# A change to a kernel

A Trainium2 kernel in raw Bass. Each change is traced through the code before it is run; then its result is given, and at the end why.

## The inputs

From the reference program:

~~~python
D_MODEL = 1024
BATCH = 1
SEQ = 256
DEPTH = 2
MEM_LEN = 256
BRANCH_WIDTH = D_MODEL // 2
N_BRANCH = 4
RWKV_HEAD_DIM = 64
RWKV_HEADS = BRANCH_WIDTH // RWKV_HEAD_DIM
RWKV_LORA = 64
RWKV_GN_EPS = 64e-5
MLA_NOPE = 64
MLA_ROPE = 32
MLA_V = 64
MLA_HEADS = BRANCH_WIDTH // MLA_V
MLA_Q_LORA = 3 * D_MODEL // 8
MLA_KV_LORA = D_MODEL // 4
ROPE_THETA = 10000.0
Q_BLOCK = 128
CONV_KERNEL = 31
XATTN_HEADS = 4
XATTN_HEAD_DIM = BRANCH_WIDTH // XATTN_HEADS
DEEPNORM_ALPHA = (2.0 * DEPTH) ** 0.25
DEEPNORM_BETA = (8.0 * DEPTH) ** -0.25
LN_EPS = 1e-5
RMS_EPS = 1e-6
MASK_VALUE = -1e30
RWKV_SHIFT_COLS = 3 * BRANCH_WIDTH + 2 * RWKV_LORA
SPLIT_SIZES = (
    RWKV_SHIFT_COLS, BRANCH_WIDTH,
    MLA_Q_LORA, MLA_KV_LORA, MLA_ROPE, BRANCH_WIDTH,
    2 * BRANCH_WIDTH, BRANCH_WIDTH,
    BRANCH_WIDTH, BRANCH_WIDTH,
    N_BRANCH * D_MODEL,
)
SPLIT_POINTS = tuple(int(s) for s in np.cumsum(SPLIT_SIZES)[:-1])
IN_COLS = int(sum(SPLIT_SIZES))
CTX_LEN = 256
def setup_inputs(seed=0):
    out = dict(first_inputs(seed))
    for name, value in second_inputs(seed + 1).items():
        if name != "x":
            out[name + "_2"] = value
    return out
def setup_inputs(seed=0):
    import zlib
    import numpy as np
    out = dict(_drawn_inputs(seed))
    spreads = {}
    factors = {'mem': 6.805,
     'b_gate': 8.0,
     'rwkv_w2': 8.0,
     'rwkv_a0': 8.0,
     'rwkv_a2': 2.935,
     'rwkv_k_k': 8.0,
     'rwkv_k_a': 8.0,
     'rwkv_lnx_g': 8.0,
     'rwkv_lnx_b': 8.0,
     'mla_q_norm': 8.0,
     'mla_w_uq': 4.362,
     'mla_kv_norm': 8.0,
     'mla_w_ukv': 3.08,
     'conv_b': 8.0,
     'conv_ln_g': 8.0,
     'conv_ln_b': 8.0,
     'xattn_w_mem_kv': 6.552,
     'b_mod_2': 2.957,
     'g_pre_2': 8.0,
     'g_post_2': 8.0,
     'na_rpb_2': 8.0,
     'swa_sink_2': 8.0}
    for name, (base, spread) in spreads.items():
        noise = np.random.default_rng([zlib.crc32(name.encode()), seed]).standard_normal(out[name].shape)
        drawn = base * np.exp(spread * noise) if base else spread * noise
        out[name] = __import__('jax').numpy.asarray(drawn.astype(out[name].dtype))
    for name, factor in factors.items():
        out[name] = (out[name] * factor).astype(out[name].dtype)
    return out
~~~

## The kernel

This version passes the check below. Parts that the changes do not touch are left out, as marked.

~~~python
import math
from contextlib import ExitStack
import numpy as np
import concourse.bass as bass
from concourse import mybir
F32 = mybir.dt.float32
F32R = mybir.dt.float32r
I32 = mybir.dt.int32
ALU = mybir.AluOpType
ACT = mybir.ActivationFunctionType
AX = mybir.AxisListType
P = 128
D = 1024
KD = D // P
T = 256
NT = T // P
DEPTH = 2
W = 512
KW = W // P
# ... lines 20 to 22 left out
PAN = 2048
RING = 4
PANELS1 = 96
MODS = 18
PAIRS = MODS // 2
MERGE_ORDER = (4, 5, 2, 3, 6, 7, 0, 1)
PANEL, USE, TURNS = {}, {}, [0, 0]
# ... lines 30 to 34 left out
        USE[name] = (bank, TURNS[bank])
        TURNS[bank] += 1
def stream_of_a_layer():
    at = [0]
    def one(name):
        turn(at[0], name)
        at[0] = 1 - at[0]
# ... lines 42 to 62 left out
        at[0] = 1 - at[0]
# ... lines 64 to 137 left out
NCON = _at
# ... lines 139 to 176 left out
def first_model(nc, io, x_tok, mod, early, out=None):
    with ExitStack() as ctx:
        def sb(name, shape, dt=F32):
            return ctx.enter_context(nc.sbuf_tensor("m1_" + name, shape, dt))
        con = early["con"]
        ring = sb("ring", [P, RING, PAN])
        hT = sb("hT", [P, N_UNITS, T])
        with ExitStack() as place:
            xF = place.enter_context(nc.sbuf_tensor("m1_xF", [P, KD, T], F32))
        xT = sb("xT", [P, KD, T], F32R)
# ... lines 187 to 193 stand in the diff
        sinb = sb("sinb", [P, T])
# ... lines 195 to 205 stand in the diff
        def units(at, n):
            return wk(at, n).rearrange("p (u t) -> p u t", t=T)
        def c(name, n=P):
            return con[:, CON[name]:CON[name] + n]
        def v(name, i=0, rows=slice(0, P)):
            return vec[rows, VEC1[name] + i:VEC1[name] + i + 1]
# ... lines 212 to 242 left out
        def mats(at, n, step=1):
# ... lines 244 to 261 left out
        slot = [s["slot0"], s["slot1"], s["slot2"], s["slot3"]]
        pow_ps, pow_dve, pow_act = ([s[n + "0"], s[n + "1"]] for n in ("pow_ps", "pow_dve", "pow_act"))
        bank_free = [s["bank_free0"], s["bank_free1"]]
# ... lines 265 to 268 left out
        def _(sp):
# ... lines 270 to 277 left out
            sp.dma_start(ring[:, 2, :], io["panels1"][2, :, :]).then_inc(slot[2], 16)
            sp.dma_start(ring[:, 3, :], io["panels1"][3, :, :]).then_inc(slot[3], 16)
            sp.dma_start(cin[:, :, :].rearrange("p k s -> p (k s)"), io["c"]).then_inc(s["c_in"], 16)
            sp.dma_start(early["vec"][:, :], io["vec2"]).then_inc(early["loaded"], 16)
            def panels(g0, g1):
                with sp.Fori(g0, g1) as g:
                    for p in range(RING):
                        sp.wait_ge(s["panel_used"], (g - 1) * RING + p + 1)
                        sp.dma_start(ring[:, p, :], io["panels1"][bass.ds(g * RING + p, 1), :, :]
                                     .rearrange("o p n -> p (o n)")).then_inc(slot[p], 16)
            panels(1, PANELS1 // RING)
            for n in range(PANELS1, PANELS1 + RING):
                sp.wait_ge(s["panel_used"], n - RING + 1)
                if n == PANELS1:
                    sp.dma_start(ring[:, 0, 0:PAN // 2], io["panels1"][n, :, 0:PAN // 2]).then_inc(s["first_in"], 16)
                    sp.dma_start(ring[:, 0, PAN // 2:], io["panels1"][n, :, PAN // 2:]).then_inc(slot[0], 16)
# ... lines 294 to 300 stand in the diff
                sp.wait_ge(s["out_st"], 16)
        @block.gpsimd
        def _(pool):
# ... lines 304 to 306 left out
            for l in range(DEPTH):
                for c_ in range(SPLITS):
                    pool.wait_ge(s["high_in"], l * SPLITS + c_ + 1)
                    nc.gpsimd.tensor_tensor(ws[:, c_ % 3, 1, :], ring[:, PANEL[("in", c_)] % RING, :],
                                            ws[:, c_ % 3, 0, :].bitcast(F32), ALU.subtract).then_inc(s["split_in"], 1)
                pool.wait_ge(s["panel_used"], l * PANELS1 + PANEL[("in", 23)] + 1)
                nc.gpsimd.tensor_tensor(xF[:, :, :], xT[:, :, :].bitcast(F32), xT_low[:, :, :].bitcast(F32), ALU.add)\
                    .then_inc(s["xF_in"], 1)
                pool.wait_ge(s["o_done"], 4 * l + 4)
                nc.gpsimd.tensor_tensor(idle, idle, idle, ALU.add)
# ... lines 317 to 322 stand in the diff
            def transpose(out, in_):
                return nc.tensor.transpose(out, in_, ident)
            for l in range(DEPTH):
                def panel(name):
                    n = PANEL[name]
                    pe.wait_ge(slot[n % RING], (l * (PANELS1 // RING) + n // RING + 1) * 16)
                    return ring[:, n % RING, :]
                def free(name):
                    b, k = USE[name]
                    pe.wait_ge(bank_free[b], l * TURNS[b] + k + 1)
# ... lines 333 to 397 left out
                out_ = free(("mem", 0))
# ... lines 399 to 586 left out
                for i in range(NT):
# ... lines 588 to 686 left out
                    def inputs(ch):
                        rows = halves[ch]
                        for h in range(HEADS):
                            at = slice(h * 64, (h + 1) * 64)
                            out_ = A(4 + ch)[64 * (h % 2):64 * (h % 2) + 64, (h // 2) * 64:(h // 2 + 1) * 64]
# ... lines 692 to 737 left out
                for n in range(4):
                    pe.wait_ge(s["merged"], 8 * l + (7 if n < 2 else 8))
                    w = panel(("out", n)).rearrange("p (k c) -> p k c", c=D)
                    for i in range(NT):
# ... lines 742 to 744 left out
                                          w[:, k, hf * 512:(hf + 1) * 512],
                                          start=(n == 0 and k == 0), stop=(n == 3 and k == 1))
# ... lines 747 to 752 stand in the diff
            act.sem_inc(bank_free[0], 1)
            act.sem_inc(bank_free[1], 1)
# ... lines 755 to 759 left out
            for l in range(DEPTH):
                def used(name):
                    act.wait_ge(s["panel_used"], l * PANELS1 + PANEL[name] + 1)
                def mod_rows(w):
                    used(("mod", 4 * w + 3))
                    b = USE[("row", w)][0]
                    a_(mrow[:, w % 2, :], bank[:, b, :], ACT.Copy).then_inc(bank_free[b], 1)
                def mod_columns(w):
                    act.wait_ge(s["mcol_ps"], l * PAIRS + w + 1)
                    b = USE[("col", w)][0]
                    a_(mod[:, bass.ds(l * 144 + 16 * w, 16)], bank[:, b, 0:16], ACT.Copy).then_inc(bank_free[b], 1)
                def gate(q, p):
# ... lines 772 to 776 left out
                    for u in range(2):
                        at = q * 4 + p * 2 + u
                        last = a_(sgate(t)[:, 2 * p + u, :], bank[:, b, u * T:(u + 1) * T], ACT.Tanh,
                                  bias=half_b[:, at:at + 1], scale=0.5)
# ... lines 781 to 784 left out
                def high(c_):
                    n = PANEL[("in", c_)]
                    act.wait_ge(slot[n % RING], (l * (PANELS1 // RING) + n // RING + 1) * 16)
                    a_(ws[:, c_ % 3, 0, :], ring[:, n % RING, :], ACT.Copy).then_inc(s["high_in"], 1)
                for n in range(2):
                    used(("mem", n))
                    a_(kmT[:, 2 * n:2 * n + 2, :], bank[:, n, :].rearrange("p (u t) -> p u t", t=T),
                       ACT.Copy).then_inc(bank_free[n], 1)
# ... lines 793 to 795 left out
                act.dma_start(vec[:, :], io["vec1"][bass.ds(l, 1), :, :].rearrange("o p n -> p (o n)")).then_inc(s["vec_in"], 16)
                act.dma_start(lora[:, :], io["lora"][bass.ds(l, 1), :, :].rearrange("o p n -> p (o n)")).then_inc(s["vec_in"], 16)
                for n in range(4):
                    act.wait_ge(s["xT_ps"], 4 * l + n + 1)
                    i, q = n // 2, n % 2
# ... lines 801 to 806 stand in the diff
                for n in range(24):
                    if n + 2 < 24:
                        high(n + 2)
                    used(("in", n))
                    units_in = 1 if n == U_L // 2 else 2
                    a_(hT[:, 2 * n:2 * n + units_in, :], bank[:, n % 2, 0:units_in * T].rearrange("p (u t) -> p u t", t=T),
                       ACT.Copy if n < 16 else ACT.Silu).then_inc(bank_free[n % 2], 1)
# ... lines 814 to 816 left out
                    if n == 6:
                        act.drain()
                        a_(lat_sq, hT[:, U_QL:U_QL + 5, :], ACT.Square).then_inc(s["lat_sq_in"], 1)
# ... lines 820 to 851 left out
                for a in range(4):
# ... lines 853 to 855 left out
                    for h in range(nh):
# ... lines 857 to 862 left out
                        last = a_(prob[:, at], src, ACT.Exp, bias=small[:, h:h + 1], scale=sc,
                                  accum_out=small[:, 8 + h:9 + h])
# ... lines 865 to 912 left out
                for i in range(NT):
# ... lines 914 to 943 left out
                    a_(Y[:, i, :], A(3), ACT.Copy).then_inc(s["y_in"], 1)
# ... lines 945 to 947 left out
                a_(Ysq, Y[:, :, :].rearrange("p i c -> p (i c)"), ACT.Square).then_inc(s["ysq_in"], 1)
                act.wait_ge(s["ystd_req"], 2 * l + 2)
                a_(small[:, 48:64], small[:, 32:48], ACT.Sqrt, bias=eps_gn[:, :], scale=1.0 / 64).then_inc(s["ystd_in"], 1)
# ... lines 951 to 953 left out
                for k in range(KW):
                    last = a_(brT[:, k, :], A(4 + k // 2)[:, (k % 2) * T:(k % 2 + 1) * T], ACT.Identity,
                              bias=v("lnx_b", k), scale=v("lnx_g", k))
                last.then_inc(s["yaff_in"], 1)
                gate(1, 1)
# ... lines 959 to 964 stand in the diff
        def _(dve):
# ... lines 966 to 971 left out
            dve.sem_inc(s["layer_done"], 1)
            dve.wait_ge(s["loaded"], 32)
# ... lines 974 to 992 left out
            dve.sem_inc(s["ang_in"], 1)
            dve.wait_ge(s["trig_in"], 1)
# ... lines 995 to 1000 stand in the diff
                for n in range(4):
# ... lines 1002 to 1004 left out
                    V.tensor_tensor(xT_low[at], A(n).rearrange("p (k t) -> p k t", t=P), xT[at].bitcast(F32),
                                    ALU.subtract).then_inc(s["xT_split"], 1)
# ... lines 1007 to 1269 left out
                V.tensor_tensor(Y3, Y3, small[:, 32:48].unsqueeze(2).broadcast_to([P, 16, 64]), ALU.subtract).then_inc(s["ystd_req"], 1)
# ... lines 1271 to 1276 left out
                V.tensor_tensor(Y3, Y3, small[:, 48:64].unsqueeze(2).broadcast_to([P, 16, 64]), ALU.mult).then_inc(s["yn_in"], 1)
                dve.wait_ge(s["yaff_in"], l + 1)
                V.tensor_tensor(brT[:, 0:4, :], brT[:, 0:4, :], bv, ALU.add)
                dve.drain()
                V.tensor_tensor(brT[:, 0:4, :], brT[:, 0:4, :], hT[:, U_GR:U_GR + 4, :], ALU.mult)
                dve.drain()
# ... lines 1283 to 1288 stand in the diff
                        dve.wait_ge(s["out_ps"], l + 1)
                    else:
                        dve.wait_ge(s["panel_used"], l * PANELS1 + PANELS1)
                    for hf in range(2):
                        V.scalar_tensor_tensor(yln[:, i, hf * 512:(hf + 1) * 512], x_tok[:, i, hf * 512:(hf + 1) * 512],
# ... lines 1294 to 1330 left out
def layout_first(inp):
    panels = np.zeros((DEPTH * PANELS1, P, PAN), np.float32)
    vec = np.zeros((DEPTH, P, NVEC1), np.float32)
    lora = np.zeros((DEPTH, P, W), np.float32)
    rows = np.zeros((DEPTH, 2 * D), np.float32)
    splits = np.cumsum([1664, 512, 384, 256, 32, 512, 1024, 512, 512, 512])
    for l in range(DEPTH):
# ... lines 1338 to 1341 left out
        def place(name, panel):
# ... lines 1343 to 1377 left out
        rows[l] = np.concatenate([inp["ln_g"][l], inp["ln_b"][l]])
# ... lines 1379 to 1381 left out
def first_io(t):
    io = dict(t)
# ... lines 1384 to 1389 left out
T2 = 512
FF = 22
HS = 4
HD = 64
PANELS2 = 80
AT_W1A, AT_W2A, AT_IN, AT_V, AT_OUT, AT_W1B, AT_W2B = 0, 22, 33, 41, 43, 47, 69
F_AQ, F_BQ, F_BQS, F_FU, F_BKS, F_AK, F_BK = 0, 3, 6, 9, 11, 12, 15
# ... lines 1397 to 1400 left out
    CON2[_name] = _at
    _at += _n
# ... lines 1403 to 1408 stand in the diff
        c[:, CON2[name]:CON2[name] + a.shape[1]] = a
    p = np.arange(P)
# ... lines 1411 to 1422 left out
    scale = 1.0 / math.sqrt(T * HD)
# ... lines 1424 to 1428 left out
    col = t % 64
    start = np.clip(col - 8, 0, 48)[:, None]
    put("columns", both(np.where((col[None, :] >= start) & (col[None, :] < start + 16), 0.0, -1e30)))
    return c
def second_model(nc, io, x_tok, mod, early, out):
    with ExitStack() as ctx:
        def sb(name, shape, dt=F32):
# ... lines 1436 to 1458 stand in the diff
        v_tok = hid[:, 16 * T2:20 * T2].rearrange("p (i c) -> p i c", c=512)
        probT = y[:, 0:2, :].rearrange("p b (k q) -> p b k q", q=P)
        ab = y[:, 2:4, :].rearrange("p i (h c) -> p (i h) c", h=2)
        modv = mod[:, :].rearrange("p (l m k s) -> p l m k s", l=DEPTH, m=9, k=KD)
        eps = small[:, 60:61]
        def c(name, n=P, at=0):
            return con[:, CON2[name] + at:CON2[name] + at + n]
        def tok(i):
# ... lines 1467 to 1475 stand in the diff
                for l in range(DEPTH) for sub in range(3)]
        NEW_X = [sum(c[3] for c in SUBS[:e]) for e in range(len(SUBS) + 1)]
# ... lines 1478 to 1483 stand in the diff
        def first_panel(l, sub):
            return l * PANELS2 + (AT_W1A, AT_IN, AT_W1B)[sub]
        @block.sync
        def _(sp):
            def biases(l):
                for i in range(NT):
                    for half in range(2):
                        qr = 2 * i + half
                        for h in range(6):
                            sp.dma_start(bias[64 * half:64 * half + 64, i, h, :].rearrange("p (r c) -> p r c", r=4),
                                         io["rpb"][l, h, 7 - qr:11 - qr, :, :].rearrange("r q c -> q r c"))\
                                .then_inc(s["bias_dma"], 16)
            def panels(g0, g1):
                with sp.Fori(g0, g1) as g:
                    for p in range(2):
# ... lines 1499 to 1506 stand in the diff
                g0, g1 = ((l - 1) * PANELS2) // 2, ((l - 1) * PANELS2 + AT_OUT + 5) // 2
                panels(max(g0, 1), g1)
                sp.wait_ge(s["mx_in"], 24 * l)
                biases(l)
            panels(g1, SHARED // 2 + 1)
            for n in range(SHARED // 2 * 2 + 2, DEPTH * PANELS2):
                sp.wait_ge(s["split_in"], n - 1)
                if n - 1 > SHARED:
                    sp.wait_ge(s["split_dve"], n - 1 - SHARED)
                sp.dma_start(ring[:, n % 2, :], io["panels2"][n, :, :]).then_inc(slot[n % 2], 16)
            for i in range(NT):
                sp.wait_ge(s["x_new"], NEW_X[-1] - NT + i + 1)
                sp.dma_start(out[0, i * P:(i + 1) * P, :], x_tok[:, i, :]).then_inc(s["out_st"], 16)
            sp.wait_ge(s["out_st"], 16 * NT)
        @block.gpsimd
        def _(pool):
# ... lines 1523 to 1525 left out
            def split(p):
                nc.gpsimd.tensor_scalar(ws[:, p, 0, :], ring[:, p, :], 1.0, 0.0, ALU.mult, ALU.add)
# ... lines 1528 to 1536 stand in the diff
                nc.gpsimd.tensor_tensor(gate, gate, gate, ALU.add)
                pool.drain()
            def split_half(p):
                nc.gpsimd.tensor_scalar(ws[:, p, 0, :], ring[:, p, :], 1.0, 0.0, ALU.mult, ALU.add).then_inc(s["high_in"], 1)
                pool.drain()
                nc.gpsimd.tensor_tensor(ws[:, p, 1, 0:PAN // 2], ring[:, p, 0:PAN // 2],
                                        ws[:, p, 0, 0:PAN // 2].bitcast(F32), ALU.subtract).then_inc(s["split_in"], 1)
# ... lines 1544 to 1548 left out
            def normalised(n):
                _, i, g = ITEMS[n]
                pool.wait_ge(s["rec_in"], n + 1)
# ... lines 1552 to 1595 left out
        def _(pe):
            mm = nc.tensor.matmul
            def parts(out, w, w_low, a, a_low, start, stop):
                mm(out, w, a, start=start, stop=False)
                mm(out, w, a_low, start=False, stop=False)
# ... lines 1601 to 1610 stand in the diff
            def gate_rows():
                pe.wait_ge(s["mods_in"], 1)
                pe.wait_ge(s["aT_split"], 2 * KD)
                nc.tensor.transpose(bank[0:DEPTH * 6 * KD, 4, 0:P], gg[:, :, :, :].rearrange("p e s k -> p (e s k)"), ident)\
                    .then_inc(s["gg_ps"], 1)
            def stream_of(e, b, b0, st, units, least):
                w = ws[:, b, :, :].rearrange("p h (u k c) -> p h u k c", u=2, k=KD)
# ... lines 1618 to 1624 stand in the diff
                return last
# ... lines 1626 to 1633 stand in the diff
                if not second:
                    last.then_inc(s["used"], 1)
                split(1)
                stream_of(e, b[1], 2, 0, (0,), KD)
                if two:
                    transposed(e, 1)
                last = stream_of(e, b[1], 2, 0, (1,), KD)
                if not second:
                    last.then_inc(s["used"], 1)
                else:
                    for p in range(2):
                        stream_of(e, b[p], 2 * p, 1, (0, 1), 0).then_inc(s["used"], 1)
# ... lines 1646 to 1732 left out
            for l in range(DEPTH):
# ... lines 1734 to 1766 left out
                def fourier(st):
                    for ch in range(2):
                        out_ = bank[:, 6 + st, ch * T:(ch + 1) * T]
# ... lines 1770 to 1859 left out
        def _(act):
            a_ = nc.scalar.activation
            def square_out(e, i, last_panel):
# ... lines 1863 to 1865 left out
                else:
                    act.wait_ge(s["used"], last_panel + 1)
                a_(y[:, i, :].rearrange("p (h c) -> p h c", h=2), bank[:, 2 * i:2 * i + 2, :], ACT.Square,
                   accum_out=small[:, 8 + i:9 + i])
                act.drain()
                a_(small[:, 12 + i:13 + i], small[:, 8 + i:9 + i], ACT.Sqrt, bias=eps, scale=1.0 / D).then_inc(s["ysd_in"], 1)
            def square_in(e, i):
                if e:
                    act.wait_ge(s["x_new"], NEW_X[e - 1] + i + 1)
                a_(y[:, i, :], tok(i), ACT.Square, accum_out=small[:, i:i + 1])
# ... lines 1876 to 1890 stand in the diff
                    a_(at, at, ACT.Identity, scale=gsc[:, 3 * l + sub, kk, st:st + 1], bias=modv[:, l, 3 * sub, kk, st:st + 1])
                act.drain()
# ... lines 1893 to 1903 stand in the diff
                if ins:
                    square_in(e, 0)
                if outs > NT:
                    square_out(e - 1, 2, last_panel)
                if ins:
# ... lines 1909 to 1966 left out
            for l in range(DEPTH):
# ... lines 1968 to 1971 left out
                for n in range(8):
# ... lines 1973 to 1975 left out
                    for u in range(2):
                        unit = 2 * n + u
                        tokens = T2 if full or unit >= F_AK else T
                        last = a_(fT[:, unit, 0:tokens], bank[:, 2 * (n % 2) + u, 0:tokens], ACT.Copy,
                                  scale=0.125 if unit < F_FU else 1.0)
# ... lines 1981 to 1992 left out
                def exps(n):
# ... lines 1994 to 1999 left out
                    for h in range(2):
                        last = a_(prob[:, n % 3, h * T2:h * T2 + keys], bank[:, 2 * (n % 2) + h, 0:keys], ACT.Exp,
                                  bias=small[:, m + h:m + h + 1], accum_out=small[:, m + 4 + h:m + 5 + h])
# ... lines 2003 to 2038 left out
        def _(dve):
            V = nc.vector
# ... lines 2041 to 2063 stand in the diff
                V.reciprocal(r, r)
                dve.drain()
# ... lines 2066 to 2078 left out
                V.scalar_tensor_tensor(out, out, small[:, 12 + i:13 + i], halves(rows[:, i // 2, :]), ALU.mult, ALU.mult)
            def added(i):
# ... lines 2081 to 2106 stand in the diff
                    added(i)
                for i in range(NT if ins else 0):
# ... lines 2109 to 2111 left out
                if ins:
# ... lines 2113 to 2254 left out
def layout_second(inp):
    panels = np.zeros((DEPTH * PANELS2, P, PAN), np.float32)
    vec = np.zeros((P, NVEC2), np.float32)
    rpb = np.zeros((DEPTH, 6, 15, 64, 64), np.float32)
    for l in range(DEPTH):
# ... lines 2260 to 2279 left out
        vec[:, VEC2["b_mod"] + 72 * l:VEC2["b_mod"] + 72 * (l + 1)] = columns(inp["b_mod_2"][l])
        vec[:, VEC2["sink"] + 6 * l:VEC2["sink"] + 6 * (l + 1)] = inp["swa_sink_2"][l][None, :]
    vec[:, 0:48] = columns(inp["g_pre_2"].reshape(-1))
    vec[:, 48:96] = columns(inp["g_post_2"].reshape(-1))
# ... lines 2284 to 2295 stand in the diff
    import concourse.bacc as bacc
    from concourse.bass_utils import run_bass_kernel_spmd
# ... lines 2298 to 2301 left out
    io = {name: nc.dram_tensor("in_" + name, a.shape, mybir.dt.from_np(a.dtype), kind="ExternalInput").ap()
# ... lines 2303 to 2307 left out
~~~

## The check

Each version is built for the chip and then run in the instruction-level simulator with its race detector on. The run must end, and the outputs must be finite and agree with the reference within bounds. A version can fail by a data race, a semaphore race, a deadlock, NaN or inf, wrong values, a read of memory that it has not written, or a refusal by the build. The simulator fills memory that was never written with NaN and refuses most reads of bytes that still belong to an earlier tile.

## Change 1, to the kernel above

~~~diff
--- before.py
+++ after.py
@@ -187,7 +187,6 @@
         cin = sb("cin", [P, KD, 2])
         cact = sb("cact", [P, KD, 34])
         memT = early["mem"][:, :].rearrange("p (k t) -> p k t", t=T)
-        brT = sb("brT", [P, 4 * KW, T])
         vec = sb("vec", [P, NVEC1])
         lora = sb("lora", [P, W])
         cosb = sb("cosb", [P, T])
@@ -195,11 +194,11 @@
         small = sb("small", [P, 192])
         half_b = sb("half_b", [P, 32])
         ext = sb("ext", [P, 14, T])
-        with ExitStack() as place:
-            work = place.enter_context(nc.sbuf_tensor("m1_work", [P, 73 * T], F32))
-        ws = sb("ws", [P, 3, 2, PAN], F32R)
-        xT_low = sb("xT_low", [P, KD, T], F32R)
-        sb("work_rest", [P, 17 * T])
+        work, ws, xT_low, brT = (early[n] for n in ("work", "ws1", "xT_low", "brT"))
+        ring2, ws2, aT, aT_low, y_ctx = (early[n] for n in ("ring", "ws", "aT", "aT_low", "rows"))
+        gsc, gg, small2, vec2, s2 = (early[n] for n in ("gsc", "gg", "small", "vec", "s"))
+        ctx_tok = early["mem"][:, :].rearrange("p (i d) -> p i d", d=D)
+        modv = mod[:, :].rearrange("p (l m k s) -> p l m k s", l=DEPTH, m=9, k=KD)
         bank = ctx.enter_context(nc.psum_tensor("m1_bank", [P, 8, 512], F32))
         def wk(at, n):
             return work[:, at * T:(at + n) * T]
@@ -294,7 +293,9 @@
                 else:
                     sp.dma_start(ring[:, n % RING, :], io["panels1"][n, :, :]).then_inc(slot[n % RING], 16)
             panels(PANELS1 // RING + 1, DEPTH * PANELS1 // RING)
-            sp.dma_start(early["mem"][:, :].rearrange("p (i d) -> p i d", d=D), io["ctx"]).then_inc(early["loaded"], 16)
+            sp.wait_ge(s["y_in"], NT * DEPTH)
+            for p in range(2):
+                sp.dma_start(ring2[:, p, :], io["panels2"][p, :, :]).then_inc(s2[f"slot{p}"], 16)
             if out is not None:
                 sp.wait_ge(s["layer_done"], DEPTH + 1)
                 sp.dma_start(out[0, :, :].rearrange("(i p) d -> p i d", p=P), x_tok[:, :, :]).then_inc(s["out_st"], 16)
@@ -317,6 +318,13 @@
                 pool.drain()
                 for rows, n in ((slice(0, 64), 1), (slice(0, 64), 3), (slice(64, 128), 0), (slice(64, 128), 2)):
                     nc.gpsimd.memset(AR[rows, :, :, n, :], 0.0).then_inc(s["zeros_in"], 1)
+            pool.drain()
+            for p in range(2):
+                pool.wait_ge(s2[f"slot{p}"], 16)
+                nc.gpsimd.tensor_scalar(ws2[:, p, 0, :], ring2[:, p, :], 1.0, 0.0, ALU.mult, ALU.add)
+                pool.drain()
+                nc.gpsimd.tensor_tensor(ws2[:, p, 1, :], ring2[:, p, :], ws2[:, p, 0, :].bitcast(F32), ALU.subtract)\
+                    .then_inc(s2["split_in"], 1)
         @block.tensor
         def _(pe):
             mm = nc.tensor.matmul
@@ -747,6 +755,26 @@
                         if n == 3 and i == 0:
                             last.then_inc(s["out_ps"], 1)
                     last.then_inc(s["panel_used"], 1)
+                    if n == 1 and l == DEPTH - 1:
+                        for b in range(2):
+                            pe.wait_ge(bank_free[b], DEPTH * TURNS[b] + 1)
+                        for i in range(NT):
+                            pe.wait_ge(s2["xn_in"], i + 1)
+                            for k in range(KD):
+                                last = transpose(bank[:, k // 2, (k % 2) * T + i * P:(k % 2) * T + (i + 1) * P],
+                                                 y_ctx[:, i, k * P:(k + 1) * P])
+                                if i == NT - 1 and k % 2:
+                                    last.then_inc(s2["xn_ps"], 1)
+            pe.wait_ge(s2["split_in"], 1)
+            w = ws2[:, 0, :, :].rearrange("p h (u k c) -> p h u k c", u=2, k=KD)
+            for k in range(KD):
+                if k % (KD // 2) == 0:
+                    pe.wait_ge(s2["aT_split"], k + KD // 2)
+                for u in range(2):
+                    out_ = bank[:, u, T:2 * T]
+                    mm(out_, w[:, 0, u, k, :], aT[:, k, T:2 * T], start=(k == 0), stop=False)
+                    mm(out_, w[:, 0, u, k, :], aT_low[:, k, T:2 * T], start=False, stop=False)
+                    mm(out_, w[:, 1, u, k, :], aT[:, k, T:2 * T], start=False, stop=(k == KD - 1))
         @block.scalar
         def _(act):
             a_ = nc.scalar.activation
@@ -801,6 +829,8 @@
                     a_(xT[:, 4 * q:4 * q + 4, i * P:(i + 1) * P],
                        A(n).rearrange("p (k t) -> p k t", t=P), ACT.Copy).then_inc(s["xT_sb"], 1)
                 used(("mem", 3))
+                if l == DEPTH - 1:
+                    act.dma_start(ctx_tok, io["ctx"]).then_inc(early["loaded"], 16)
                 for n in range(2):
                     a_(vmem[:, n, :], bank[:, n, :], ACT.Copy).then_inc(bank_free[n], 1)
                 act.wait_ge(s["vec_in"], 32 * (l + 1))
@@ -959,6 +989,31 @@
                 mod_columns(8)
                 act.wait_ge(s["rw_done"], l + 1)
                 act.dma_start(ln_rows, io["ln_rows"][bass.ds(l, 1), :].partition_broadcast(P)).then_inc(s["rows_in"], 16)
+                if l == DEPTH - 1:
+                    act.wait_ge(early["loaded"], 32)
+                    act.wait_ge(s2["eps_in"], 1)
+                    for i in range(NT):
+                        a_(y_ctx[:, i, :], ctx_tok[:, i, :], ACT.Square, accum_out=small2[:, NT + i:NT + i + 1])
+                        act.drain()
+                        a_(small2[:, 4 + NT + i:5 + NT + i], small2[:, NT + i:NT + i + 1], ACT.Sqrt, bias=small2[:, 60:61],
+                           scale=1.0 / D).then_inc(s2["sd_in"], 1)
+                    for i in range(NT):
+                        act.wait_ge(s2["rn_in"], i + 1)
+                        a_(y_ctx[:, i, :], ctx_tok[:, i, :], ACT.Copy, scale=small2[:, 4 + NT + i:5 + NT + i])\
+                            .then_inc(s2["xn_in"], 1)
+                    act.wait_ge(s2["mods_in"], 1)
+                    for j0 in (0, 2):
+                        act.wait_ge(s2["xn_ps"], j0 + 2)
+                        for k in range(2):
+                            at = bank[:, j0 + 1, k * T:(k + 1) * T]
+                            unit = 2 * (j0 + 1) + k
+                            a_(at, at, ACT.Identity, scale=gsc[:, 0, unit, 1:2], bias=modv[:, 0, 0, unit, 1:2])
+                        act.drain()
+                        for j in (j0 + 1, j0):
+                            if j == j0:
+                                act.wait_ge(s2["op_in"], j0 // 2 + 1)
+                            a_(aT[:, 2 * j:2 * j + 2, T:2 * T], bank[:, j, :].rearrange("p (k t) -> p k t", t=T),
+                               ACT.Copy).then_inc(s2["aT_in"], 1)
                 act.wait_ge(s["ln_var"], l + 1)
                 a_(small[:, 70:72], small[:, 68:70], ACT.Sqrt, bias=eps_ln[:, :]).then_inc(s["ln_std"], 1)
         @block.vector
@@ -995,6 +1050,48 @@
             V.tensor_scalar(sinb[64:128, :], sinb[64:128, :], con[64:128, CON["rope_sign"]:CON["rope_sign"] + 1],
                             None, ALU.mult)
             dve.drain()
+            def context_first():
+                V.memset(small2[:, 60:61], 1e-6).then_inc(s2["eps_in"], 1)
+                dve.wait_ge(early["loaded"], 32)
+                b, k = USE[("col", PAIRS - 1)]
+                dve.wait_ge(bank_free[b], (DEPTH - 1) * TURNS[b] + k + 2)
+                m_all = mod[:, :].rearrange("p (n s) -> p n s", s=2)
+                V.tensor_tensor(m_all, m_all, vec2[:, VEC2["b_mod"]:VEC2["b_mod"] + 144].unsqueeze(2).broadcast_to([P, 144, 2]), ALU.add)
+                dve.drain()
+                for l in range(DEPTH):
+                    for sub in range(3):
+                        j = 3 * l + sub
+                        gp = vec2[:, VEC2["g_pre"] + 8 * j:VEC2["g_pre"] + 8 * j + 8].unsqueeze(2).broadcast_to([P, KD, 2])
+                        gq = vec2[:, VEC2["g_post"] + 8 * j:VEC2["g_post"] + 8 * j + 8].unsqueeze(2).broadcast_to([P, KD, 2])
+                        V.scalar_tensor_tensor(gsc[:, j, :, :], modv[:, l, 3 * sub + 1, :, :], 1.0, gp, ALU.add, ALU.mult)
+                        V.scalar_tensor_tensor(gg[:, j, :, :].rearrange("p s k -> p k s"), modv[:, l, 3 * sub + 2, :, :],
+                                               1.0 if sub == 1 else 0.5, gq, ALU.mult, ALU.mult)
+                dve.drain()
+                dve.sem_inc(s2["mods_in"], 1)
+                for i in range(NT):
+                    dve.wait_ge(s2["sd_in"], i + 1)
+                    r, total = small2[:, 4 + NT + i:5 + NT + i], small2[:, NT + i:NT + i + 1]
+                    t, u = small2[:, 48:49], small2[:, 50:51]
+                    V.tensor_scalar(t, total, 1.0 / D, 1e-6, ALU.mult, ALU.add)
+                    V.reciprocal(r, r)
+                    dve.drain()
+                    V.tensor_scalar(u, r, r, t, ALU.mult, ALU.mult)
+                    dve.drain()
+                    V.tensor_scalar(u, u, -0.5, 1.5, ALU.mult, ALU.add)
+                    dve.drain()
+                    V.tensor_scalar(r, r, u, None, ALU.mult)
+                    dve.drain()
+                    dve.sem_inc(s2["rn_in"], 1)
+                for j0 in (0, 2):
+                    dve.wait_ge(s2["xn_ps"], j0 + 1)
+                    for k in (2 * j0, 2 * j0 + 1):
+                        at = bank[:, j0, (k % 2) * T:(k % 2 + 1) * T]
+                        last = V.tensor_scalar(at, at, gsc[:, 0, k, 1:2], modv[:, 0, 0, k, 1:2], ALU.mult, ALU.add)
+                    last.then_inc(s2["op_in"], 1)
+                    for n, j in enumerate((j0 + 1, j0)):
+                        dve.wait_ge(s2["aT_in"], j0 + n + 1)
+                        V.tensor_tensor(aT_low[:, 2 * j:2 * j + 2, T:2 * T], bank[:, j, :].rearrange("p (k t) -> p k t", t=T),
+                                        aT[:, 2 * j:2 * j + 2, T:2 * T].bitcast(F32), ALU.subtract).then_inc(s2["aT_split"], 2)
             def over_heads(x, n):
                 return x.unsqueeze(1).broadcast_to([x.shape[0], n, x.shape[-1]])
             for l in range(DEPTH):
@@ -1283,6 +1380,8 @@
                 dve.sem_inc(s["rw_done"], 1)
                 for q in (0, 1):
                     merge(q)
+                if l == DEPTH - 1:
+                    context_first()
                 stats = small[:, 112:136].rearrange("p (i k) -> p i k", i=2)
                 for i in range(NT):
                     if i == 0:
@@ -1403,6 +1502,7 @@
 NCON2 = _at
 VEC2 = {"g_pre": 0, "g_post": 48, "b_mod": 96, "sink": 240}
 NVEC2 = 252
+EARLY = "slot0 slot1 split_in eps_in mods_in sd_in xn_in xn_ps aT_in aT_split op_in rn_in".split()
 def constants_second():
     c = np.zeros((P, NCON2), np.float32)
     def put(name, a):
@@ -1436,23 +1536,17 @@
             return ctx.enter_context(nc.sbuf_tensor("m2_" + name, shape, dt))
         con = sb("con", [P, NCON2])
         vec, ctx_tok = early["vec"], early["mem"][:, :].rearrange("p (i d) -> p i d", d=D)
-        ring = sb("ring", [P, 2, PAN])
-        ws = sb("ws", [P, 2, 2, PAN], F32R)
+        ring, ws, aT, aT_low, rows, gsc, gg, small = (early[n] for n in (
+            "ring", "ws", "aT", "aT_low", "rows", "gsc", "gg", "small"))
         y = sb("y", [P, 4, D])
-        aT = sb("aT", [P, KD, T2], F32R)
         hidT = sb("hidT", [P, FF, T2])
         sg = sb("sg", [P, 2, T2])
-        rows = sb("rows", [P, 2, D])
         bias = sb("bias", [P, NT, 6, T])
-        aT_low = sb("aT_low", [P, KD, T2], F32R)
         with ExitStack() as attention:
             prob = attention.enter_context(nc.sbuf_tensor("m2_prob", [P, 3, 2 * T2], F32))
         hs = sb("hs", [P, HS, 2, T2], F32R)
-        gsc = sb("gsc", [P, DEPTH * 3, KD, 2])
-        gg = sb("gg", [P, DEPTH * 3, 2, KD])
         gg_rows = sb("gg_rows", [DEPTH * 6 * KD, P])
         gg_dram = nc.dram_tensor("m2_gg_dram", (DEPTH * 3, 2 * D), F32).ap()
-        small = sb("small", [P, 104 + 6 * DEPTH])
         bank = ctx.enter_context(nc.psum_tensor("m2_bank", [P, 8, 512], F32))
         hid = hidT[:, :, :].rearrange("p u t -> p (u t)")
         fT = hidT[:, 0:16, :]
@@ -1467,9 +1561,9 @@
             return x_tok[:, i, :] if i < NT else ctx_tok[:, i - NT, :]
         ident = early["con"][:, CON["ident"]:CON["ident"] + P]
         s = {n: ctx.enter_context(nc.semaphore("m2_" + n)) for n in (
-            "slot0 slot1 high_in split_in split_dve tables bias_dma used eps_in mods_in sd_in xn_in xn_ps aT_in aT_split op_in rn_in gg_ps gg_st "
+            "high_in split_dve tables bias_dma used gg_ps gg_st "
             "rows_in h_free sg_in hs_free hs_in hs_split acc_in ysd_in x_new f_free roped v_in "
-            "sc_ps mx_in exp_in pt_ps pt_sb rec_in norm_in o_ps o_high o_split v_ps ab_ps ab_in f_ps f_in f_split out_st").split()}
+            "sc_ps mx_in exp_in pt_ps pt_sb rec_in norm_in o_ps o_high o_split v_ps ab_ps ab_in f_ps f_in f_split out_st").split()} | early["s"]
         slot = [s["slot0"], s["slot1"]]
         block = ctx.enter_context(nc.Block())
         SUBS = [(l, sub, 2 if (l == DEPTH - 1 and sub == 2) else 4, 2 if (l == DEPTH - 1 and sub > 0) else 4)
@@ -1478,6 +1572,12 @@
         ACC = [sum(c[3] - 1 for c in SUBS[:e]) for e in range(len(SUBS) + 1)]
         IN_TILES = [sum(c[2] for c in SUBS[:e]) for e in range(len(SUBS) + 1)]
         IN_STREAMS = [n // NT for n in IN_TILES]
+        def tile_at(e, i):
+            return IN_TILES[e] + (i + NT * (e == 0)) % (2 * NT)
+        def stream_at(e, st):
+            return IN_STREAMS[e] + (st + (e == 0)) % 2
+        def banks_at(e, st):
+            return 4 * (st + (e == 0))
         IN_F = [0, 2]
         ITEMS = [(l, i, g) for l in range(DEPTH) for i in range(4 if l < DEPTH - 1 else 2) for g in range(6)]
         SHARED = (DEPTH - 1) * PANELS2 + AT_W1B + 2
@@ -1499,8 +1599,6 @@
                         sp.wait_ge(s["split_in"], (g - 1) * 2 + p + 1)
                         sp.dma_start(ring[:, p, :], io["panels2"][bass.ds(g * 2 + p, 1), :, :]
                                      .rearrange("o p n -> p (o n)")).then_inc(slot[p], 16)
-            for p in range(2):
-                sp.dma_start(ring[:, p, :], io["panels2"][p, :, :]).then_inc(slot[p], 16)
             sp.dma_start(con[:, :], io["con2"]).then_inc(s["tables"], 16)
             biases(0)
             for l in range(1, DEPTH):
@@ -1528,9 +1626,6 @@
                 pool.drain()
                 nc.gpsimd.tensor_tensor(ws[:, p, 1, :], ring[:, p, :], ws[:, p, 0, :].bitcast(F32), ALU.subtract)\
                     .then_inc(s["split_in"], 1)
-            for p in range(2):
-                pool.wait_ge(slot[p], 16)
-                split(p)
             def come(p, loads, used):
                 pool.wait_ge(slot[p], loads * 16)
                 pool.wait_ge(s["used"], used)
@@ -1601,10 +1696,10 @@
                 return mm(out, w_low, a, start=False, stop=stop)
             def transposed(e, st):
                 for i in range(NT):
-                    pe.wait_ge(s["xn_in"], IN_TILES[e] + NT * st + i + 1)
+                    pe.wait_ge(s["xn_in"], tile_at(e, NT * st + i) + 1)
                     for j in range(KD // 2):
                         for k in (2 * j, 2 * j + 1):
-                            last = nc.tensor.transpose(bank[:, 4 * st + j, (k % 2) * T + i * P:(k % 2) * T + (i + 1) * P],
+                            last = nc.tensor.transpose(bank[:, banks_at(e, st) + j, (k % 2) * T + i * P:(k % 2) * T + (i + 1) * P],
                                                        y[:, NT * st + i, k * P:(k + 1) * P], ident)
                         if i == NT - 1:
                             last.then_inc(s["xn_ps"], 1)
@@ -1618,7 +1713,7 @@
                 at = slice(st * T, (st + 1) * T)
                 for k in range(KD):
                     if k % (KD // 2) == 0:
-                        pe.wait_ge(s["aT_split"], KD * (IN_STREAMS[e] + st) + max(k + KD // 2, least))
+                        pe.wait_ge(s["aT_split"], KD * stream_at(e, st) + max(k + KD // 2, least))
                     for u in units:
                         last = parts(bank[:, b0 + u, at], w[:, 0, u, k, :], w[:, 1, u, k, :],
                                      aT[:, k, at], aT_low[:, k, at], k == 0, k == KD - 1)
@@ -1626,8 +1721,12 @@
             def lead(e, n0, second):
                 def split(p):
                     pe.wait_ge(s["split_in"], n0 + p + 1)
-                two = SUBS[e][2] > NT
+                two = SUBS[e][2] > NT and e > 0
                 b = [n0 % 2, (n0 + 1) % 2]
+                if e == 0:
+                    split(1)
+                    stream_of(e, b[1], 2, 1, (0, 1), KD)
+                    second = False
                 transposed(e, 0)
                 split(0)
                 last = stream_of(e, b[0], 0, 0, (0, 1), KD // 2)
@@ -1876,15 +1975,15 @@
                 act.drain()
                 a_(small[:, 4 + i:5 + i], small[:, i:i + 1], ACT.Sqrt, bias=eps, scale=1.0 / D).then_inc(s["sd_in"], 1)
             def scaled(e, i):
-                act.wait_ge(s["rn_in"], IN_TILES[e] + i + 1)
+                act.wait_ge(s["rn_in"], tile_at(e, i) + 1)
                 a_(y[:, i, :], tok(i), ACT.Copy, scale=small[:, 4 + i:5 + i]).then_inc(s["xn_in"], 1)
             def high(e, st, j0):
                 l, sub = SUBS[e][0:2]
-                base = IN_STREAMS[e] + st
+                base = stream_at(e, st)
                 if e == 0:
                     act.wait_ge(s["mods_in"], 1)
                 act.wait_ge(s["xn_ps"], 4 * base + j0 + 2)
-                b = 4 * st + j0 + 1
+                b = banks_at(e, st) + j0 + 1
                 for k in range(2):
                     at = bank[:, b, k * T:(k + 1) * T]
                     kk = 2 * (j0 + 1) + k
@@ -1893,11 +1992,11 @@
                 for j in (j0 + 1, j0):
                     if j == j0:
                         act.wait_ge(s["op_in"], 2 * base + j0 // 2 + 1)
-                    a_(aT[:, 2 * j:2 * j + 2, st * T:(st + 1) * T], bank[:, 4 * st + j, :].rearrange("p (k t) -> p k t", t=T),
+                    a_(aT[:, 2 * j:2 * j + 2, st * T:(st + 1) * T], bank[:, banks_at(e, st) + j, :].rearrange("p (k t) -> p k t", t=T),
                        ACT.Copy).then_inc(s["aT_in"], 1)
             def transition(e, last_panel=None):
                 outs = SUBS[e - 1][3] if e else 0
-                ins = SUBS[e][2] if e < len(SUBS) else 0
+                ins = (SUBS[e][2] if e else NT) if e < len(SUBS) else 0
                 a_(small[:, 62:63], eps, ACT.Sqrt)
                 for i in range(min(outs, NT)):
                     square_out(e - 1, i, last_panel)
@@ -2041,23 +2140,9 @@
             def bc(x, n):
                 return x.unsqueeze(1).broadcast_to([x.shape[0], n, x.shape[-1]])
             dve.sem_inc(s["h_free"], 2)
-            V.memset(eps, 1e-6).then_inc(s["eps_in"], 1)
             nsink = small[:, 104:104 + 6 * DEPTH]
-            dve.wait_ge(early["loaded"], 32)
-            m_all = mod[:, :].rearrange("p (n s) -> p n s", s=2)
-            V.tensor_tensor(m_all, m_all, vec[:, VEC2["b_mod"]:VEC2["b_mod"] + 144].unsqueeze(2).broadcast_to([P, 144, 2]), ALU.add)
-            dve.drain()
-            for l in range(DEPTH):
-                for sub in range(3):
-                    j = 3 * l + sub
-                    gp = vec[:, VEC2["g_pre"] + 8 * j:VEC2["g_pre"] + 8 * j + 8].unsqueeze(2).broadcast_to([P, KD, 2])
-                    gq = vec[:, VEC2["g_post"] + 8 * j:VEC2["g_post"] + 8 * j + 8].unsqueeze(2).broadcast_to([P, KD, 2])
-                    V.scalar_tensor_tensor(gsc[:, j, :, :], modv[:, l, 3 * sub + 1, :, :], 1.0, gp, ALU.add, ALU.mult)
-                    V.scalar_tensor_tensor(gg[:, j, :, :].rearrange("p s k -> p k s"), modv[:, l, 3 * sub + 2, :, :], 1.0 if sub == 1 else 0.5, gq,
-                                           ALU.mult, ALU.mult)
             V.tensor_scalar(nsink, vec[:, VEC2["sink"]:VEC2["sink"] + 6 * DEPTH], -1.0, None, ALU.mult)
             dve.drain()
-            dve.sem_inc(s["mods_in"], 1)
             def inverse(r, total):
                 t, u = small[:, 48:49], small[:, 50:51]
                 V.tensor_scalar(t, total, 1.0 / D, 1e-6, ALU.mult, ALU.add)
@@ -2081,26 +2166,26 @@
                 out = bank[:, 2 * i:2 * i + 2, :]
                 V.tensor_tensor(halves(tok(i)), halves(tok(i)), out, ALU.add).then_inc(s["x_new"], 1)
             def normed(e, i):
-                dve.wait_ge(s["sd_in"], IN_TILES[e] + i + 1)
+                dve.wait_ge(s["sd_in"], tile_at(e, i) + 1)
                 inverse(small[:, 4 + i:5 + i], small[:, i:i + 1])
                 dve.sem_inc(s["rn_in"], 1)
             def low(e, st, j0):
                 l, sub = SUBS[e][0:2]
                 at = slice(st * T, (st + 1) * T)
-                base = IN_STREAMS[e] + st
+                base = stream_at(e, st)
                 dve.wait_ge(s["xn_ps"], 4 * base + j0 + 1)
                 for k in (2 * j0, 2 * j0 + 1):
-                    out = bank[:, 4 * st + j0, (k % 2) * T:(k % 2 + 1) * T]
+                    out = bank[:, banks_at(e, st) + j0, (k % 2) * T:(k % 2 + 1) * T]
                     last = V.tensor_scalar(out, out, gsc[:, 3 * l + sub, k, st:st + 1], modv[:, l, 3 * sub, k, st:st + 1],
                                            ALU.mult, ALU.add)
                 last.then_inc(s["op_in"], 1)
                 for n, j in enumerate((j0 + 1, j0)):
                     dve.wait_ge(s["aT_in"], 4 * base + j0 + n + 1)
-                    V.tensor_tensor(aT_low[:, 2 * j:2 * j + 2, at], bank[:, 4 * st + j, :].rearrange("p (k t) -> p k t", t=T),
+                    V.tensor_tensor(aT_low[:, 2 * j:2 * j + 2, at], bank[:, banks_at(e, st) + j, :].rearrange("p (k t) -> p k t", t=T),
                                     aT[:, 2 * j:2 * j + 2, at].bitcast(F32), ALU.subtract).then_inc(s["aT_split"], 2)
             def transition(e):
                 outs = SUBS[e - 1][3] if e else 0
-                ins = SUBS[e][2] if e < len(SUBS) else 0
+                ins = (SUBS[e][2] if e else NT) if e < len(SUBS) else 0
                 for i in range(min(outs, NT)):
                     branch(e - 1, i)
                     dve.drain()
@@ -2284,12 +2369,28 @@
     return {"panels2": panels, "vec2": vec, "rpb": rpb, "con2": constants_second(), "ctx": inp["ctx_2"][0]}
 def program(nc, io, out):
     with ExitStack() as ctx:
-        x_tok = ctx.enter_context(nc.sbuf_tensor("x_tok", [P, NT, D], F32))
-        mod = ctx.enter_context(nc.sbuf_tensor("mod", [P, DEPTH * 9 * KD * 2], F32))
-        early = {"vec": ctx.enter_context(nc.sbuf_tensor("m2_vec", [P, NVEC2], F32)),
-                 "con": ctx.enter_context(nc.sbuf_tensor("m1_con", [P, NCON], F32)),
-                 "mem": ctx.enter_context(nc.sbuf_tensor("memT_ctx", [P, NT * D], F32)),
-                 "loaded": ctx.enter_context(nc.semaphore("m2_loaded"))}
+        def sb(name, shape, dt=F32):
+            return ctx.enter_context(nc.sbuf_tensor(name, shape, dt))
+        x_tok = sb("x_tok", [P, NT, D])
+        mod = sb("mod", [P, DEPTH * 9 * KD * 2])
+        early = {"vec": sb("m2_vec", [P, NVEC2]), "con": sb("m1_con", [P, NCON]), "mem": sb("memT_ctx", [P, NT * D]),
+                 "loaded": ctx.enter_context(nc.semaphore("m2_loaded")),
+                 "gsc": sb("m2_gsc", [P, DEPTH * 3, KD, 2]), "gg": sb("m2_gg", [P, DEPTH * 3, 2, KD]),
+                 "small": sb("m2_small", [P, 104 + 6 * DEPTH]),
+                 "s": {n: ctx.enter_context(nc.semaphore("m2_" + n)) for n in EARLY}}
+        with ExitStack() as place:
+            early["work"] = place.enter_context(nc.sbuf_tensor("m1_work", [P, 73 * T], F32))
+        with ExitStack() as place:
+            early["ws1"] = place.enter_context(nc.sbuf_tensor("m1_ws", [P, 3, 2, PAN], F32R))
+            early["xT_low"] = place.enter_context(nc.sbuf_tensor("m1_xT_low", [P, KD, T], F32R))
+        early["ring"] = sb("m2_ring", [P, 2, PAN])
+        early["ws"] = sb("m2_ws", [P, 2, 2, PAN], F32R)
+        early["aT_low"] = sb("m2_aT_low", [P, KD, T2], F32R)
+        early["rows"] = sb("m2_rows", [P, 2, D])
+        sb("work_rest", [P, T])
+        with ExitStack() as place:
+            early["brT"] = place.enter_context(nc.sbuf_tensor("m1_brT", [P, 4 * KW, T], F32))
+        early["aT"] = sb("m2_aT", [P, KD, T2], F32R)
         first_model(nc, io, x_tok, mod, early)
         second_model(nc, io, x_tok, mod, early, out)
 def kernel(**inputs):
~~~

### Trace

1. Hunks in order.
- `first_model` allocations: `work`, `ws`, `xT_low`, `brT` now come from `early`, with second-model names `ring2, ws2, aT, aT_low, y_ctx, gsc, gg, small2, vec2, s2`.
- SP: the ctx load goes; two `ring2` loads after `s["y_in"]` >= 4.
- Pool: splits of `ws2` into `s2["split_in"]`.
- PE: context transposes into banks 0..3 after out panel n=1 of the last layer; a final stream into banks 0, 1 columns T:2T.
- ACT: ctx load after `used(("mem", 3))`; squares, scaling, `aT`.
- DVE: `context_first`.
- `second_model`: shared SBUF and semaphores, `tile_at`, `stream_at`, `banks_at`, `lead`; removed loads, splits, memset and modulation.
- `program`: the overlay in `early`.

2. Overlay addresses. With base B, `work` is 73 KiB and closed. `ws1` takes B..B+48 and `xT_low` B+48..56, closed. Then `ring` B..16, `ws` 16..48, `aT_low` 48..64, `rows` 64..72, `work_rest` 72..73: exactly 73 KiB. `brT` (16 KiB) and `aT` (8·512·4 = 16 KiB) share 73..89. The always-live addition is `gsc`, `gg`, `small`, about 1.2 KiB; the total cannot be formed from the printed lines. Sizes fit one another.

3. Do the `work` bytes die in time? `ring2` is loaded after `y_in` = NT·DEPTH = 4, from SP, after the last panels were issued. The offsets of `Y`, `sgate`, `ln_rows`, `yln` are in omitted lines. No verdict can rest there.

4. `aT` over `brT`. `aT[:, k, T:2T]` is written by ACT after `xn_ps`. PE signals that after its transposes, behind the branch matmuls, and TensorE matmuls complete in program order by the Trainium skill's TensorE page. DVE's own uses of `brT` precede `merge`, hence `context_first`, whose chain ACT waits on. Any branch reader on PE is finished; where the merged operand lies is omitted.

5. Context data. `act.dma_start(ctx_tok, io["ctx"])` follows `used(("mem", 3))`, so the printed mem panels are consumed before `memT` is overwritten. `loaded` reaches 16 from `vec2` plus 16 from this load; in the lines that the diff adds, both waiters ask for 32, so neither DMA can be mistaken for the other.

6. Mod readiness. DVE waits `(DEPTH - 1) * TURNS[b] + k + 2`. The bank semaphore starts at 1, and PE's use k waits for `l*TURNS[b] + k + 1`, so release k makes it `+ k + 2`. That is the copy of column pair 8; earlier copies are earlier on ACT's strict FIFO. ACT reads `modv` and `gsc` only after `mods_in`. Closed.

7. Is there a cycle? DVE finishes `merge(0)`, `merge(1)` before `context_first`, so PE's `merged` waits are met. ACT waits `eps_in`, gives `sd_in` 1, 2; DVE gives `rn_in` 1, 2; ACT gives `xn_in` 1, 2; PE, after out panel 1, transposes and gives `xn_ps` 1..4. DVE then gives `op_in` 1, ACT `aT_in` 1 (bank 1) and 2 (bank 0), DVE `aT_split` 2, 4; the second round gives `aT_in` 3, 4 and `aT_split` 6, 8. Of the context chain, PE's `out_ps` needs only `xn_in`, and DVE waits for `out_ps` afterwards. The final stream waits `split_in` 1, then `aT_split` 4 and 8. SP needs only `y_in` for the ring loads. No cycle.

8. Bank pairing. ACT scales bank j0+1 while DVE scales bank j0; DVE reads j0+1 after `aT_in` j0+1; ACT reads j0 after `op_in`. The last DVE read of j0 waits for `aT_in` j0+2, which also orders it after its own write. Banks 0 and 1 are both consumed at `aT_split` 4, before the k=0 matmul with `start` overwrites their columns T:2T. For k=4 the wait is 8. Banks 0, 1 entry is guarded by `bank_free`. Which banks hold the out accumulators is in omitted lines 742 to 744; if those were 2 and 3 the transposes would collide, but that is not shown.

9. DVE small statistics: `t` and `r` are followed by a drain before `u`; every further step drains; `rn_in` comes after a drain. ACT drains between `accum_out` and `Sqrt`. New operands are legal: Pool touches only SBUF, each new VectorE instruction has one PSUM tensor input at most, PSUM writes are 4-byte.

10. Second-model counters. `tile_at(0, 0)` = 2, `tile_at(0, 1)` = 3, so token tiles wait for `sd_in`, `rn_in`, `xn_in` 3 and 4, behind the context's two. `stream_at(0, 0)` = 1 and `stream_at(0, 1)` = 0, so `xn_ps` starts at 4 and `aT_split` runs 12 to 16; `gate_rows` asking 16 is met. `banks_at(0, 0)` = 4, so token transposes use 4..7 and leave 0..3. `ins` = 2 for e = 0 in both engines. `split_in` is already 2, which equals the deleted splits; `slot` carries 16 each. For e > 0 the new functions reduce to the old expressions, `i` and `st` being in range. Counts agree.

11. `lead` for e = 0: PE runs `stream_of(e, b[1], 2, 1, (0, 1), KD)`, filling banks 2, 3 columns T:2T; then `transposed(e, 0)`, then `stream_of(e, b[0], 0, 0, (0, 1), KD // 2)`, filling banks 0, 1 columns 0:T; then panel 1 for st=0. `second = False` removes the old loop `stream_of(e, b[p], 2 * p, 1, (0, 1), 0)`. So who writes banks 0, 1 columns T:2T in the second model? Nothing in it for panel 0. Only the final stream of `first_model` does: `out_ = bank[:, u, T:2 * T]`.

12. Do the values survive physically? The later `start` on columns 0:T clears only has_written bits of banks 0 and 1, not data, per the Trainium skill's PSUM page, and the context group was already complete. The numbers remain on the chip, so this is not a wrong-value fault.

13. Under which tensor do they remain? `first_model` has `bank = ctx.enter_context(nc.psum_tensor("m1_bank", ...))` inside its own `ExitStack`, which closes on return. `second_model` enters another tensor, `nc.psum_tensor("m2_bank", [P, 8, 512], F32)`. The change hands every newly carried SBUF tensor and semaphore over through `early`, but no PSUM tensor; neither `bank` line is altered.

14. Is the region read under `m2_bank` before a write? Panel 0 at e = 0 is the first feed-forward panel with `T2` = 512 tokens; its units are banks 0 and 1, consumed after `used` >= 1. The reader is in omitted lines, but the context half has no other source: the removed loop produced it in exactly those columns, and it must be read there for the result to exist. Those bytes were last written by `m1_bank`, an earlier tile, and the simulator refuses such a read.

15. Weighing. Semaphore counts, order and arithmetic hold where visible. Overlay lifetimes in `work` and the banks of the out accumulators remain unseen and could hide a race, but no printed line shows one. The one fault visible on every schedule is the carried PSUM half: banks 0 and 1, columns 256..511, written as `m1_bank` and needed as `m2_bank`. The forecast is a refused read at the first panel of the second model; a pass would require the simulator to let PSUM contents cross the two tensors.

Verdict before the run: it reads memory that it has not written, or goes out of bounds (chance of passing: 30 in 100).

### Result

The version read memory that it had not written, or went out of bounds.

~~~text
RuntimeError: Attempt to read data for psum tensor m2_bank (id: 2) accessed memory that's potentially conflicting with
  - m1_bank (line 202, 
~~~

## Why change 1 failed

Another version passed the same check. Against the failing version:

~~~diff
--- before.py
+++ after.py
@@ -199,7 +199,7 @@
         gsc, gg, small2, vec2, s2 = (early[n] for n in ("gsc", "gg", "small", "vec", "s"))
         ctx_tok = early["mem"][:, :].rearrange("p (i d) -> p i d", d=D)
         modv = mod[:, :].rearrange("p (l m k s) -> p l m k s", l=DEPTH, m=9, k=KD)
-        bank = ctx.enter_context(nc.psum_tensor("m1_bank", [P, 8, 512], F32))
+        bank = early["bank"]
         def wk(at, n):
             return work[:, at * T:(at + n) * T]
         def units(at, n):
@@ -1547,7 +1547,7 @@
         hs = sb("hs", [P, HS, 2, T2], F32R)
         gg_rows = sb("gg_rows", [DEPTH * 6 * KD, P])
         gg_dram = nc.dram_tensor("m2_gg_dram", (DEPTH * 3, 2 * D), F32).ap()
-        bank = ctx.enter_context(nc.psum_tensor("m2_bank", [P, 8, 512], F32))
+        bank = early["bank"]
         hid = hidT[:, :, :].rearrange("p u t -> p (u t)")
         fT = hidT[:, 0:16, :]
         v_tok = hid[:, 16 * T2:20 * T2].rearrange("p (i c) -> p i c", c=512)
@@ -2374,7 +2374,8 @@
         x_tok = sb("x_tok", [P, NT, D])
         mod = sb("mod", [P, DEPTH * 9 * KD * 2])
         early = {"vec": sb("m2_vec", [P, NVEC2]), "con": sb("m1_con", [P, NCON]), "mem": sb("memT_ctx", [P, NT * D]),
-                 "loaded": ctx.enter_context(nc.semaphore("m2_loaded")),
+                 "bank": ctx.enter_context(nc.psum_tensor("bank", [P, 8, 512], F32)),
+                  "loaded": ctx.enter_context(nc.semaphore("m2_loaded")),
                  "gsc": sb("m2_gsc", [P, DEPTH * 3, KD, 2]), "gg": sb("m2_gg", [P, DEPTH * 3, 2, KD]),
                  "small": sb("m2_small", [P, 104 + 6 * DEPTH]),
                  "s": {n: ctx.enter_context(nc.semaphore("m2_" + n)) for n in EARLY}}
~~~

The change moves the context half of the first feed-forward panel ahead. At the end of `first_model`, PE writes `out_ = bank[:, u, T:2 * T]` for u = 0, 1, and `bank` there is `nc.psum_tensor("m1_bank", [P, 8, 512], F32)`. In `second_model`, `lead` sets `second = False` for e = 0, which drops the loop that wrote those columns for panel 0. The later stream with st = 0 fills columns 0 to 255 only.

So columns 256 to 511 of banks 0 and 1 must be read under `nc.psum_tensor("m2_bank", [P, 8, 512], F32)`, a different tensor entered after `m1_bank` was closed. Those bytes still belong to `m1_bank`, and the read through `m2_bank` is refused. The ownership rule is stated with the check and shown by the message, which names both tensors. The reading instruction is not printed; that it is panel 0's reader is likely.

The repair allocates one `"bank"` in `program` and sets `bank = early["bank"]` in both models, so writer and reader share a tensor. It changes ownership, not arithmetic or waits.

Whether a chip would be harmed is not run. PSUM data persist, and by the PSUM page `first_mm` clears bits, not data. Each `[P, 8, 512]` tensor of 4-byte elements takes 16 KiB per partition, which is the whole of PSUM, so both cover the same banks and the numbers would be expected to survive.

The trace in hindsight. The forecast was right. Steps 11 to 14 decided it: the context columns have `m1_bank` as writer and `m2_bank` as reader.

Step 12 is right but leaves a premise unsaid: "The numbers remain on the chip" needs both tensors at equal addresses, and that holds because each of them fills all eight banks of PSUM.

Step 5 says "both waiters ask for 32"; besides ACT and DVE in the first model, TensorE in `second_model` waits for 32 too, in a left-out line, and only the old VectorE waiter there is deleted.

Steps 3, 4, 8 and 14 rested partly on left-out lines. The repaired version's pass settles in the simulator the open doubts about `work` lifetimes and the out accumulators' banks; no chip run settles them.

To carry over. When a change makes one phase leave a result in PSUM for the next, check that writer and reader use the same allocated tensor, as was done here for the SBUF buffers and semaphores.
